# A change to a kernel

A Trainium2 kernel in raw Bass. Each change is traced through the code before it is run; then its result is given, and at the end why.

## The inputs

From the reference program:

~~~python
D_MODEL = 1024
BATCH = 1
SEQ = 512
DEPTH = 1
GRID_W = 64
CTX_LEN = 256
MIX_WIDTH = D_MODEL // 2
HEAD_DIM = 64
GQA_HEADS = MIX_WIDTH // HEAD_DIM
GQA_KV_HEADS = GQA_HEADS // 4
NA_HEADS = MIX_WIDTH // HEAD_DIM
NA_WIN_ROWS = 8
NA_WIN_COLS = 16
FOURIER_WIDTH = MIX_WIDTH
FOURIER_GROUPS = 4
FOURIER_GROUP_DIM = FOURIER_WIDTH // FOURIER_GROUPS
CONV_WIDTH = MIX_WIDTH
CONV_KERNEL = 31
N_BRANCHES = 4
N_EXPERTS = 16
N_EXPERT_GROUPS = 4
EXPERTS_PER_GROUP = N_EXPERTS // N_EXPERT_GROUPS
TOP_K = 2
EXPERT_FF = D_MODEL // 2
Q_BLOCK = 128
ROPE_THETA = 10000.0
EPS = 1e-6
ATTN_SCALE = HEAD_DIM ** -0.5
GQA_Q_WIDTH = GQA_HEADS * HEAD_DIM
GQA_KV_WIDTH = GQA_KV_HEADS * HEAD_DIM
NA_WIDTH = NA_HEADS * HEAD_DIM
PROJ_SIZES = (GQA_Q_WIDTH, GQA_KV_WIDTH, GQA_KV_WIDTH, NA_WIDTH, NA_WIDTH, NA_WIDTH,
              FOURIER_WIDTH, 2 * CONV_WIDTH, N_BRANCHES * D_MODEL)
PROJ_SPLITS = tuple(int(v) for v in np.cumsum(PROJ_SIZES)[:-1])
DEPTH_2 = 2
RET_HEADS = 4
def setup_inputs(seed=0):
    out = dict(first_inputs(seed))
    for name, value in second_inputs(seed + 1).items():
        if name != "x":
            out[name + "_2"] = value
    return out
def setup_inputs(seed=0):
    import zlib
    import numpy as np
    out = dict(_drawn_inputs(seed))
    spreads = {}
    factors = {'norm1_g': 3.274,
     'q_norm_g': 8.0,
     'k_norm_g': 8.0,
     'na_rpb': 8.0,
     'conv_b': 3.572,
     'conv_norm_g': 5.69,
     'attn_norm_w_2': 2.677,
     'ret_norm_w_2': 6.888,
     'dsa_kv_norm_w_2': 8.0,
     'final_norm_w_2': 2.669}
    for name, (base, spread) in spreads.items():
        noise = np.random.default_rng([zlib.crc32(name.encode()), seed]).standard_normal(out[name].shape)
        drawn = base * np.exp(spread * noise) if base else spread * noise
        out[name] = jnp.asarray(drawn.astype(out[name].dtype))
    for name, factor in factors.items():
        out[name] = (out[name] * factor).astype(out[name].dtype)
    return out
~~~

## The kernel

This version passes the check below. Parts that the changes do not touch are left out, as marked.

~~~python
from contextlib import ExitStack
import concourse.bass as bass
from concourse import mybir
import numpy as np
F32 = mybir.dt.float32
F32R = mybir.dt.float32r
I32 = mybir.dt.int32
ALU = mybir.AluOpType
ACT = mybir.ActivationFunctionType
AX = mybir.AxisListType
P = 128
D = 1024
S = 512
# ... lines 14 to 18 left out
UN = 512
# ... lines 20 to 23 left out
NMOD = 4
NLATE = 8
NTAP = 31
PADT = NTAP // 2
# ... lines 28 to 45 left out
V_BMOD, V_N1, V_N2, V_ATT, V_MLP, V_CB, V_CG, V_C, V_CC, V_GF, V_ALL = 0, 48, 56, 64, 80, 96, 100, 104, 112, 120, 128
# ... lines 47 to 50 left out
    def at(self, name, k=1):
        v = self.n.get(name, 0) + k
        for i, adds in self.frames:
            if adds.get(name, 0):
                v = i * adds[name] + v
        return v
# ... lines 57 to 60 left out
    def skip(self, name, k=1):
        self.n[name] = self.n.get(name, 0) + k
# ... lines 63 to 65 left out
        before = dict(self.n)
# ... lines 67 to 95 left out
def program(nc, t, out, turns, only_first=False):
    ctx = ExitStack()
    with ctx:
# ... lines 99 to 102 left out
        sems = Sems(nc, ctx)
# ... lines 104 to 112 left out
        Z = sb("Z", [P, 4, S + 2 * PADT])
        F = sb("F", [P, 2, 512])
# ... lines 115 to 119 left out
        VT = sb("VT", [P, V_ALL])
        MODP = sb("MODP", [P, 52, 2])
        MOD = MODP[:, 4:52, :]
# ... lines 123 to 134 left out
        SM = sb("SM", [P, 4, 32])
# ... lines 136 to 143 left out
        TP = ctx.enter_context(nc.psum_tensor("TPP", [P, 1024], F32))
# ... lines 145 to 201 left out
        WR = Z[:, 0, 0:NK * NEXP].rearrange("p (k e) -> p k e", k=NK)
        ZERO = Z[0:1, 1, 0:64]
# ... lines 204 to 219 left out
        ZF = flat(Z[:])
# ... lines 221 to 261 left out
        BANKS = [f"bank_free{j}" for j in range(4)]
        @block.sync
        def _(sp):
            T = Tally(sp, turns, "sp", {})
            slot = [0]
            def unit(src, n=UN, paused=False):
                s = slot[0]
                slot[0] ^= 1
                sp.wait_ge(sems["w_lo"], T.next("w_lo"))
                if paused:
                    sp.sem_inc(sems["paused"], 1)
                sp.dma_start(W[s][:, :, 0:n], src.rearrange("(k p) n -> p k n", p=P)).then_inc(sems[f"w_landed{s}"], 16)
            def blk(w, col, n=UN, paused=False):
                for r in range(2):
                    unit(w[r * UN:(r + 1) * UN, bass.ds(col, n)], n, paused)
# ... lines 277 to 284 left out
            load(VR[V_N1:V_N2, :], rows(t["norm1_g"][0]), "vec_landed")
            load(VR[V_N2:V_ATT, :], rows(t["norm2_g"][0]), "vec_landed")
# ... lines 287 to 298 left out
            def late_unit(u):
                if u < 2:
                    sp.wait_ge(sems["norm_xn"], NC + NT)
                else:
                    sp.wait_ge(sems["mod_lo"], 2 * NMOD + u - 1)
                load(LATE[u % 2], t["w_mod"][0][u % 2 * UN:(u % 2 + 1) * UN, (NMOD + u // 2) * UN:(NMOD + u // 2 + 1) * UN]
                     .rearrange("(k p) n -> p k n", p=P), f"side_landed{u % 2}")
# ... lines 306 to 315 left out
            w = t["w_in"][0]
            for m in range(6, 8):
                sp.wait_ge(sems["mod_lo"], m - 3)
                mod_unit(m)
            blk(w, 512, 256)
            load(WR, t["w_router"].rearrange("(k p) e -> p k e", p=P), "wr_landed")
            load(RC, t["k_ropec"], "tab_landed")
            load(RS, t["k_ropes"], "tab_landed")
            load(GQ, row(t["q_norm_g"][0], HD), "tab_landed")
            load(GK, row(t["k_norm_g"][0], HD), "tab_landed")
            load(MSK[:], t["k_colmask"], "tab_landed")
            load(CM[:], t["k_reversed"], "tab_landed")
            load(RB[:], row(t["router_bias"], NEXP), "tab_landed")
            sp.wait_ge(sems["rpb_zero"], T.next("rpb_zero"))
            load(rpb_d[:, 0:RPAD], ZERO[:, 0:RPAD], "rpb_stored")
            load(rpb_d[:, RPBS - 64:RPBS], ZERO, "rpb_stored")
            load(rpb_d[:, RPAD:RPBS - 64], t["na_rpb"].rearrange("o h m c -> o (h m c)"), "rpb_stored")
            blk(w, 1280)
            blk(w, 1792)
            blk(w, 0)
            late_unit(0)
            late_unit(1)
            blk(w, 1280)
            blk(w, 512, 256)
            blk(w, 768)
            late_unit(2)
            late_unit(3)
            blk(w, 1792)
            late_unit(4)
            late_unit(5)
            blk(w, 2304)
            late_unit(6)
            late_unit(7)
            sp.wait_ge(sems["norm_tr"], T.next("norm_tr", 2 * NK))
            load(BV[:, 0:4, :], t["k_dft"].rearrange("(k p) s -> p k s", p=P), "fou_landed")
# ... lines 351 to 359 stand in the diff
                sp.wait_ge(sems["side_lo"], T.next("side_lo", 4))
                sp.sem_inc(sems["paused"], 1)
                gate_unit(u, col)
            def heads(count, base, nk, bias=None, before=None, gates=None, first=True, next_bias=None):
                def qk(h, s):
                    for r in range(2):
                        load(QS[s][r * HD:(r + 1) * HD, :], pick(qT_d, h), f"qk_landed{s}")
                        load(KS[s][r * HD:(r + 1) * HD, 0:nk], pick(kT_d, h)[:, 0:nk], f"qk_landed{s}")
                def values(h, s):
                    load(VS[s][:, 0:nk // P, :], pick(v_d, h)[0:nk, :].rearrange("(t p) d -> p t d", p=P), f"head_landed{s}")
                if first:
                    for s in range(2):
                        if before:
                            before(s)
                        qk(base + s, s)
                    for s in range(2):
                        if bias is not None:
                            bias(s, s)
                        values(base + s, s)
                T.skip("head_o", 2)
                def later(i):
                    if gates is not None:
                        next_gates(0, i * 512 + (gates + 512))
                    for s in range(2):
                        sp.wait_ge(sems["head_lo"], T.next("head_lo"))
                        sp.sem_inc(sems["paused"], 1)
                        qk(i * 2 + (base + 2 + s), s)
                    if gates is not None:
                        next_gates(1, i * 512 + (gates + 768))
                    for s in range(2):
                        if bias is None:
                            T.skip("head_nm", NT)
                        else:
                            sp.wait_ge(sems["head_nm"], T.next("head_nm", NT))
                            sp.sem_inc(sems["paused"], 1)
# ... lines 395 to 479 left out
            sp.wait_ge(sems["mod_lo"], 2 * NMOD + 2 * NLATE)
            for u in range(2):
                gate_unit(u, 3840 + 256 * u)
            sp.wait_ge(sems["rpb_stored"], T.at("rpb_stored", 16 * 3))
# ... lines 484 to 491 left out
            heads(8, 8, KEYS, na_bias, gates=3840 + 2048, first=False)
# ... lines 493 to 518 left out
            def experts_weights():
                first = T.at("w_lo", 1)
                T.skip("w_lo", NUNIT)
                expert = {}
                for m, (n, p) in enumerate(UNITS):
                    own = n if p < 4 else n - 1
                    sp.wait_ge(sems["w_lo"], first + m - (0 if m < 2 else 2))
# ... lines 526 to 672 left out
        def _(pe):
# ... lines 674 to 676 left out
            def unit(act, k0, form, n, start, stop, nj=4, ready=None, each=None, cols_at=lambda j: slice(j * P, (j + 1) * P)):
                s = slot[0]
                slot[0] ^= 1
                pe.wait_ge(sems["w_lo"], T.next("w_lo"))
                ah, al = act
                cols = n if form == "T" else ah.shape[2]
                for j in range(nj):
                    if start:
                        pe.wait_ge(sems[BANKS[j]], T.at(BANKS[j]))
                    q = []
                    for k in range(UK):
                        for wp, ap in ((WH, ah), (WL, ah), (WH, al)):
                            if form == "F":
                                q.append((wp[s][:, k, j * P:(j + 1) * P], ap[:, k0 + k, :]))
                            else:
                                q.append((ap[:, k0 + k, cols_at(j)], wp[s][:, k, 0:n]))
                    for a, (lt, rh) in enumerate(q):
                        if ready and j == 0 and a % 3 == 0:
                            pe.wait_ge(sems[ready], T.next(ready))
                        mm = pe.matmul(BK[j][:, 0:cols], lt, rh, start=start and a == 0,
                                       stop=stop and a == len(q) - 1, skip_group_check=True)
                    mm.then_inc(sems["gemm_done"], 4 // nj)
                    if each:
                        each(j)
                if start:
                    for b in BANKS:
                        T.skip(b)
# ... lines 704 to 733 left out
            def blk(act, form, n=UN, nj=4, ready=None):
                unit(act, 0, form, n, True, False, nj, ready)
                unit(act, 4, form, n, False, True, nj, ready)
# ... lines 737 to 745 left out
            def normed_blk(form="F", n=UN, warm=0):
# ... lines 747 to 763 left out
                unit(h, 0, form, n, True, False, ready="norm_lo", each=rest)
# ... lines 765 to 773 left out
            def mod_column(i):
                pe.wait_ge(sems["bank_free0"], T.next("bank_free0"))
                pe.wait_ge(sems["mod_out"], i)
                for j in range(4):
                    mm = pe.transpose(TP[:, j * 4:j * 4 + 4], F[0:4, 0, j * P:(j + 1) * P], IDN[0:4, 0:4])
                mm.then_inc(sems["mod_col"], 1)
            pe.wait_ge(sems["bank_free0"], T.next("bank_free0"))
            for m in range(2 * NMOD):
                pe.wait_ge(sems["mod_lo"], m + 1)
# ... lines 783 to 790 left out
                if m % 2 == 0 and m > 0:
                    mod_column(m // 2 - 1)
            mod_column(NMOD - 1)
            T.skip("bank_free0", -1)
            pe.wait_ge(sems["mod_out"], NMOD)
            pe.wait_ge(sems["norm_xn"], T.next("norm_xn", NC))
            turn("norm", cols_of(CTN), NC, NK)
            blk(cx, "T", 256, 2, "norm_lo")
            pe.wait_ge(sems["norm_xn"], T.next("norm_xn", NT))
            def x_turned(k0):
                def go(j):
                    k = k0 + j
                    if k >= 2:
                        pe.wait_ge(sems["norm_free"], T.next("norm_free"))
                    for i in range(NT):
                        c0 = (k % 2) * 512 + i * P
                        mm = pe.transpose(TP[:, c0:c0 + P], XN[:, i, k * P:(k + 1) * P], IDN[:])
                    mm.then_inc(sems["norm_tr"], 1)
                return go
            unit(cx, 0, "F", UN, True, False, each=x_turned(0))
            unit(cx, 4, "F", UN, False, True, each=x_turned(4))
            pe.wait_ge(sems["norm_free"], T.next("norm_free", 2))
            pe.wait_ge(sems["tm_ready"], T.next("tm_ready"))
            turn("sink", cols_of(TM), NC, 1)
            blk(cx, "T", UN, 2)
            blk(h, "T", ready="norm_lo")
            blk(h, "F")
            pe.wait_ge(sems["tm_ready"], T.next("tm_ready"))
            turn("sink", cols_of(TM), NT, 4)
            blk(h, "T", 256)
            blk(h, "F")
            pe.wait_ge(sems["tm_ready"], T.next("tm_ready"))
            turn("sink", cols_of(TM), NT, 1)
            blk(h, "T")
            halved = lambda j: slice(j // 2 * 256 + j % 2, j // 2 * 256 + 256, 2)
# ... lines 826 to 839 stand in the diff
                pe.wait_ge(sems[b], T.at(b))
            def token_sums(g):
                for j in (0, 2, 1, 3):
                    mm = pe.matmul(FOU[g % 2][:, j % 2 * 512:(j % 2 + 1) * 512], TM[:, j, g * P:(g + 1) * P], BV[:, j, :],
                                   start=j < 2, stop=j >= 2, skip_group_check=True)
                mm.then_inc(sems["fo_a"], 1)
            def feature_sums(g):
                pe.wait_ge(sems["fo_cp"], T.next("fo_cp"))
                if g:
                    pe.wait_ge(sems["fo_o"], T.next("fo_o"))
                for part in range(2):
                    mm = pe.matmul(TP[:, 0:512], DG[:, part * P:(part + 1) * P], F[:, part, :],
                                   start=part == 0, stop=part == 1)
                mm.then_inc(sems["fo_b"], 1)
            token_sums(0)
            token_sums(1)
            for g in range(4):
                feature_sums(g)
# ... lines 858 to 866 stand in the diff
                wh, wl = gblk(GWH[u]), gblk(GWL[u])
                if n % 4 == 0:
                    pe.wait_ge(sems["side_lo"], T.next("side_lo", 4))
                if half == 0:
                    pe.wait_ge(sems["gt_ev"], T.next("gt_ev"))
                for k in range(half * UK, half * UK + UK):
                    for a, (wp, ap) in enumerate(((wh, hH), (wl, hH), (wh, hL))):
                        mm = pe.matmul(BK[1][:, :], wp[:, k, j * P:(j + 1) * P], ap[:, k, :], start=k == 0 and a == 0,
                                       stop=k == NK - 1 and a == 2, skip_group_check=True)
                if half == 1:
                    mm.then_inc(sems["side_mm"], 1)
            def attend(count, loads, keys, PTB, read, eye, beside=None):
                chunks = lambda n: range(0, keys(n % NT), 512)
                def scores(n):
                    s, tt = (n // NT) % 2, n % NT
                    if tt == 0:
                        pe.wait_ge(sems["head_lo"], T.next("head_lo"))
                    nk = keys(tt)
                    for c0 in range(0, nk, 512):
                        c1 = min(nk, c0 + 512)
                        dst = SCS[n % 2][:, c0:c1]
                        pe.matmul(dst, QX[s][:, tt * P:(tt + 1) * P], KX[s][:, c0:c1], start=True, stop=False,
                                  skip_group_check=True)
                        mm = pe.matmul(dst, QX[s][:, tt * P:(tt + 1) * P], KL[s][:, c0:c1], start=False, stop=True,
                                       skip_group_check=True)
                    mm.then_inc(sems["head_s"], 1)
                def turned(n):
                    pe.wait_ge(sems["head_exp"], T.next("head_exp") if read == "head_nm" else T.at("head_exp", 0))
                    for c, c0 in enumerate(chunks(n)):
                        pe.wait_ge(sems["head_ptc"], T.next("head_ptc:free"))
                        bank = (n if len(chunks(n)) == 1 else c) % 2 * 512
                        for k0 in range(c0, min(c0 + 512, keys(n % NT)), P):
                            mm = pe.transpose(TP[:, bank + k0 - c0:bank + k0 - c0 + P], PR[n % 2][:, k0:k0 + P], eye[:])
                        mm.then_inc(sems["head_pt"], 1)
                def values(s, free=True):
# ... lines 902 to 921 left out
                def body(first, last):
                    for n in range(2 * NT):
# ... lines 924 to 928 left out
                        if n == 0 and not first:
# ... lines 930 to 937 left out
                        if n == NT:
                            values(0, not first)
# ... lines 940 to 959 left out
            def mixed_attention(l):
# ... lines 961 to 996 left out
                def product(u, j, bank, k, first, last):
# ... lines 998 to 1001 left out
                    pe.matmul(bank, hH[:, k0, cols], WOH[l][u][:, k, :], start=first, stop=False, skip_group_check=True)
# ... lines 1003 to 1021 left out
                def body(i):
                    first, last = i == 0, i == 5
                    for n in range(2 * NT):
# ... lines 1025 to 1031 left out
                        if n % NT == 0 and not (first and n == 0):
                            values(1 if n == 0 else 0, not first)
# ... lines 1034 to 1125 left out
            def experts():
                first = T.at("w_lo", 1)
# ... lines 1128 to 1140 left out
                def unit_of(m, n, p):
                    pe.wait_ge(sems["w_lo"], first + m)
# ... lines 1143 to 1180 left out
            def layer(l):
# ... lines 1182 to 1191 left out
                def indexed(u):
                    def go(j):
                        index()
                        if j == 3 and IXTURNS[u] == 5:
                            index()
                    return go
# ... lines 1198 to 1214 left out
                def retention(u):
                    def go(j):
                        hd, part = (u * 4 + j) // 5, (u * 4 + j) % 5
                        s = hd % 2
                        if part == 0:
                            pe.wait_ge(sems[f"head_landed{s}"], T.next(f"head_landed{s}", 64))
                        if part < 2:
                            for kt in (2 * part, 2 * part + 1):
                                if part == 1:
                                    pe.wait_ge(sems["ret_d"], T.next("ret_d"))
                                pe.matmul(SC[:, (kt % 2) * 512:(kt % 2) * 512 + S - kt * P], KS[s][0:HD, kt * P:(kt + 1) * P],
                                          QS[s][0:HD, kt * P:S], start=True, stop=True,
                                          skip_group_check=True).then_inc(sems["ret_s"], 1)
                            return
                        if part == 2:
                            pe.wait_ge(sems["ret_d"], T.next("ret_d", 2))
                        for tt in ((0, 1), (2,), (3,))[part - 2]:
                            if hd or tt >= 2:
                                pe.wait_ge(sems["ret_oe"], T.next("ret_oe"))
                            for kt in range(tt + 1):
                                mm = pe.matmul(OBR[tt % 2], RPR[:, kt, (tt - kt) * P:(tt - kt + 1) * P],
                                               VS[s][:, kt, :], start=kt == 0, stop=kt == tt, skip_group_check=True)
                            mm.then_inc(sems["ret_o"], 1)
                    return go
# ... lines 1239 to 1259 left out
                unit(h, 0, "F", UN, True, False, each=index_keys)
                unit(h, 4, "F", UN, False, True, each=latents_turned)
                unit(h, 0, "T", UN, True, False, each=indexed(0))
                unit(h, 4, "T", UN, False, True, each=latent)
                unit(h, 0, "T", UN, True, False, each=indexed(2))
                unit(h, 4, "T", UN, False, True, each=indexed(3))
                unit(h, 0, "F", UN, True, False, each=rotated_turned)
                pe.wait_ge(sems["ix_act"], T.next("ix_act", 2))
                unit(h, 4, "F", UN, False, True, each=retention(0))
                unit(h, 0, "F", UN, True, False, each=retention(1))
                unit(h, 4, "F", UN, False, True, each=retention(2))
                unit(h, 0, "T", UN, True, False, each=retention(3))
                unit(h, 4, "T", UN, False, True, each=retention(4))
# ... lines 1273 to 1286 left out
        def _(act):
# ... lines 1288 to 1296 left out
            def unit(evac=None, more=True, loads=1):
                if more:
                    hi(None, loads)
                T.skip("gemm_done:out", 4)
                if evac is not None:
                    T.skip("gemm_done:out", -4)
                    evac()
                    T.skip("gemm_done:out", 4)
            def blk(evac=None, more=True):
                unit()
                unit(evac, more)
                for b in BANKS:
                    T.skip(b)
            def out(j, nj=4):
                act.wait_ge(sems["gemm_done"], T.at("gemm_done:out", (j + 1) * (4 // nj)))
            def copies(dst, cols=UN, nj=4, ready=None, each=None, scale=None):
                def go():
                    for j in range(nj):
                        out(j, nj)
                        if each:
                            each(j)
                        act.activation(dst(j), BK[j][:, 0:cols], ACT.Copy,
                                       scale=1.0 if scale is None else scale[:, j:j + 1]).then_inc(sems[BANKS[j]], 1)
                    for j in range(nj, 4):
                        act.sem_inc(sems[BANKS[j]], 1)
                    if ready:
                        act.wait_ge(sems[BANKS[nj - 1]], T.at(BANKS[nj - 1]))
                        act.sem_inc(sems[ready], 1)
                return go
# ... lines 1326 to 1395 left out
            for i in range(NMOD):
                norms_in(i)
                for m in (2 * i + 2, 2 * i + 3):
                    if m < 2 * NMOD:
# ... lines 1400 to 1405 left out
            act.wait_ge(sems["mod_out"], NMOD)
# ... lines 1407 to 1416 left out
            act.activation(WRH, WR, ACT.Copy).then_inc(sems["wr_hi"], 1)
            unit(copies(lambda j: ST[s1][:, j, 0:C], C, 4, "st_filled1"), False)
            for b in BANKS:
                T.skip(b)
            def kv_sink(nt, ready):
                vt = flat(ST[0][:, 2:4, :]).rearrange("p (t c) -> p t c", t=8)
                sink("sink", 1, lambda k: ST[0][:, 0, 0:nt * P], nt * P)
                act.activation(vt[:, 0:nt, :], TM[:, 0:nt, P:256], ACT.Copy).then_inc(sems["act_self"], 1)
                act.wait_ge(sems["act_self"], T.next("act_self"))
                act.sem_inc(sems[ready], 1)
            kv_sink(NC, "st_filled0")
            s = begin(STORES_1, "ctx_nv")
            blk(copies(lambda j: ST[0][:, j, :], UN, 2, "st_filled0"))
            blk(copies(lambda j: TM[:, j, :], UN, 4, "tm_in"))
            begin(STORES_1, "nk")
            blk(copies(lambda j: ST[0][:, j, :], UN, 4, "st_filled0"))
            begin(STORES_1, "q")
            sink("sink", 4, lambda k: ST[1][:, k, :])
            act.sem_inc(sems["st_filled1"], 1)
            blk(copies(lambda j: TM[:, j, 0:256], 256, 4, "tm_in"))
            begin(STORES_1, "nq")
            def queries_reversed():
                tiles = lambda ap: ap.rearrange("p (t q) -> p t q", t=NT)
                for j in range(4):
                    out(j)
                    act.activation(tiles(ST[1][:, j, :]), tiles(BK[j])[:, :, ::-1], ACT.Copy).then_inc(sems[BANKS[j]], 1)
                act.wait_ge(sems[BANKS[3]], T.at(BANKS[3]))
                act.sem_inc(sems["st_filled1"], 1)
            blk(queries_reversed)
            begin(STORES_1, "kv")
            kv_sink(NT, "st_filled0")
            begin(STORES_1, "nv")
            blk(copies(lambda j: ST[1][:, j, :], UN, 4, "st_filled1"))
            blk(copies(lambda j: TM[:, j, :], UN, 4, "fou_in"))
            begin(STORES_1, "fourier")
# ... lines 1452 to 1464 stand in the diff
                    act.wait_ge(sems[f"side_landed{u}"], T.next(f"side_landed{u}", 16))
                c = slice(q * 512, (q + 1) * 512)
                act.activation(GWH[u][:, c], GWS[u][:, c], ACT.Copy).then_inc(sems["side_hi"], 1)
            def gates(n, first, more):
                if more or n < 4:
                    gate_hi(1 - n // 4, n % 4)
                if n % 2:
                    b = n // 2 % 2
                    act.wait_ge(sems["side_mm"], T.next("side_mm"))
                    if not first or n >= 4:
                        act.wait_ge(sems[f"gt_stored{b}"], T.next(f"gt_stored{b}", 16))
                    act.activation(F[:, b, :], BK[1], ACT.Copy).then_inc(sems["gt_ev"], 1)
            def attend(count, keys, biased, PTB, beside=None, final=False):
                def rounded(s):
                    act.wait_ge(sems[f"qk_landed{s}"], T.next(f"qk_landed{s}", 64))
                    act.activation(QX[s], QS[s][:], ACT.Copy, scale=1.0 if biased else SCALE)
                    act.activation(KX[s][:, 0:keys(NT - 1)], KS[s][:, 0:keys(NT - 1)], ACT.Copy).then_inc(sems["head_hi"], 1)
                def exponential(n):
                    nk = keys(n % NT)
                    act.wait_ge(sems["head_nm"], T.next("head_nm"))
                    src = SB[n % 2] if biased else SCS[n % 2]
                    act.activation(PR[n % 2][:, 0:nk], src[:, 0:nk], ACT.Exp, bias=NM[:, n % 2:n % 2 + 1],
                                   scale=-1.0 if biased else 1.0,
                                   accum_out=DENA[:, n // NT, n % NT:n % NT + 1]).then_inc(sems["head_exp"], 1)
                def body(last, first=False):
                    for n in range(2 * NT):
                        s, tt = n // NT, n % NT
                        if n + 1 < 2 * NT or not last:
                            exponential((n + 1) % (2 * NT))
                        if tt == 1 and not (last and s == 1):
                            rounded(1 - s)
                        if beside:
                            beside(n, first, not (last and final))
                        if tt == 0:
                            act.wait_ge(sems["head_o"], T.next("head_o:free"))
# ... lines 1500 to 1520 left out
            def mixed_attention(l):
# ... lines 1522 to 1544 left out
                def body(i, first, last):
                    for n in range(2 * NT):
# ... lines 1547 to 1554 left out
                        if first and n == NT:
# ... lines 1556 to 1559 left out
                        if n == 2 and not first:
# ... lines 1561 to 1570 left out
            for u in range(2):
                T.skip(f"side_landed{u}", 16 * NLATE)
# ... lines 1573 to 1578 left out
            def skip_banks():
                for b in BANKS:
                    T.skip(b)
# ... lines 1582 to 1594 left out
            for i in range(4):
                unit()
                skip_banks()
# ... lines 1598 to 1604 left out
                skip_banks()
# ... lines 1606 to 1697 left out
            def layer(l):
                split_direct(NK, hH[:], lambda k: VT[:, V_ATT + l * 8 + k:V_ATT + l * 8 + k + 1])
# ... lines 1700 to 1708 left out
                def indexed(u):
                    def go(j):
                        relu()
                        if j == 3 and IXTURNS[u] == 5:
                            relu()
                    return go
# ... lines 1715 to 1745 left out
                def relus(u):
                    def go():
                        for j in range(4):
                            indexed(u)(j)
                    return go
# ... lines 1751 to 1781 left out
                skip_banks()
# ... lines 1783 to 1804 left out
                split_direct(NK, hH[:], lambda k: VT[:, V_MLP + l * 8 + k:V_MLP + l * 8 + k + 1])
                for hf in range(2):
                    half_square(NT - 1, hf, "x5")
                def chunk(c, last=False):
# ... lines 1809 to 1818 left out
                    skip_banks()
# ... lines 1820 to 1823 left out
                    skip_banks()
# ... lines 1825 to 1844 left out
        def _(v):
# ... lines 1846 to 1849 left out
            link_sem = "dve_self"
            def link(ins):
                ins.then_inc(sems[link_sem], 1)
                v.wait_ge(sems[link_sem], T.next(link_sem))
# ... lines 1854 to 1860 left out
            def unit(evac=None, more=True):
                if more:
                    lo()
                if evac is not None:
                    evac()
                T.skip("gemm_done:out", 4)
            def blk(evac=None, more=True):
                unit()
                unit(evac, more)
                skip_banks()
            def skip_banks():
                for b in BANKS:
                    T.skip(b)
# ... lines 1874 to 1958 left out
            link(v.tensor_copy(VT[:], TP[:, 0:V_ALL]))
            v.tensor_tensor(VT[:, V_ATT:V_ATT + NK], VT[:, V_ATT:V_ATT + NK], VT[:, V_GF:V_GF + NK], ALU.mult)
# ... lines 1961 to 1970 left out
            T.skip("bank_free0", NMOD)
# ... lines 1972 to 1982 left out
                v.tensor_tensor(WL[m % 2][:], MW[MW_AT[m]], WH[m % 2][:].bitcast(F32), ALU.subtract).then_inc(sems["mod_lo"], 1)
            mod_lo(0)
            mod_lo(1)
            for i in range(NMOD):
                norms_in(i)
                for m in (2 * i + 2, 2 * i + 3):
                    if m < 2 * NMOD:
                        mod_lo(m)
                v.wait_ge(sems["mod_col"], T.next("mod_col"))
                v.tensor_reduce(MOD[:, i * 4:i * 4 + 4, :], TP[:, 0:16].rearrange("p (j h m) -> p j m h", h=2, m=2), AX.X,
                                ALU.add).then_inc(sems["mod_out"], 1)
            v.wait_ge(sems["mod_out"], NMOD)
            link(v.tensor_tensor(MOD[:, 0:16, :], MOD[:, 0:16, :], VT[:, V_BMOD:V_BMOD + 16].unsqueeze(2).to_broadcast([P, 16, 2]),
                                 ALU.add))
            for r, m in ((0, 0), (1, 1)):
                ins = v.scalar_tensor_tensor(AF[:, r, :], MOD[:, 8:16, m], 1.0, VT[:, V_N1:V_N2], ALU.add, ALU.mult)
            link(ins)
            lo()
            split("norm", NK, cH, cL, lambda k: AF[:, 1, k:k + 1], lambda k: MOD[:, k, 1:2], C)
# ... lines 2002 to 2006 left out
            skip_banks()
            T.skip("gemm_done:out", 4)
            lo()
            x_split = lambda ks: split("norm", NK, hH[:], hL[:], lambda k: AF[:, 0, k:k + 1], lambda k: MOD[:, k, 0:1], ks=ks)
# ... lines 2011 to 2020 left out
            skip_banks()
            blk()
            def late(u):
                v.wait_ge(sems[f"side_landed{u % 2}"], 16 * (u // 2 + 2))
                acc = LSUM[u // 2]
                for k in range(UK):
                    c = CF[:, 0, u % 2 * UK + k, 0:1]
                    if u % 2 == 0 and k == 0:
                        link(v.tensor_scalar(acc, LATE[0][:, 0, :], c, None, ALU.mult))
                    else:
                        link(v.scalar_tensor_tensor(acc, LATE[u % 2][:, k, :], c, acc, ALU.mult, ALU.add))
                v.sem_inc(sems["mod_lo"], 1)
            def late_columns(first):
                v.wait_ge(sems["mod_col"], T.next("mod_col"))
                c = 16 + 4 * first
                at = 512 + 16 * first
                link(v.tensor_tensor(MOD[:, c:c + 16, 0], TP[:, at:at + 64].rearrange("p (c n) -> p c n", n=4)[:, :, 0],
                                     VT[:, V_BMOD + c:V_BMOD + c + 16], ALU.add))
                v.sem_inc(sems["mod_out"], 1)
            unit()
            unit()
            skip_banks()
            late(0)
            late(1)
            v.wait_ge(sems["tm_in"], T.next("tm_in"))
            unit()
            rms(heads4(TM), NT, 8, GQ)
            unit()
            skip_banks()
            rope(heads4(TM), NT, 8)
            v.sem_inc(sems["tm_ready"], 1)
            blk()
            v.wait_ge(sems["tm_in"], T.next("tm_in"))
            rms(heads4(TM[:, :, 0:P]), NT, 2, GK)
            rope(heads4(TM[:, :, 0:P]), NT, 2)
            v.sem_inc(sems["tm_ready"], 1)
            for u in (2, 4, 6):
                unit()
                late(u)
                unit()
                skip_banks()
                late(u + 1)
            def fourier(g):
                odd = Z[:, 2 + g % 2, 0:512]
                parts = lambda ap: ap.rearrange("p (a k) -> p a k", a=2)
                v.wait_ge(sems["fo_a"], T.next("fo_a"))
                link(v.tensor_copy(odd, FOU[g % 2][:, 512:1024]))
                if g:
                    v.wait_ge(sems["fo_b"], T.at("fo_b", g))
# ... lines 2070 to 2091 stand in the diff
                    nk = keys(NT - 1)
                    v.wait_ge(sems["head_hi"], T.next("head_hi"))
                    v.scalar_tensor_tensor(QX[s][HD:P, :], QS[s][HD:P, :], 1.0 if bias is not None else SCALE,
                                           QX[s][HD:P, :].bitcast(F32), ALU.mult, ALU.subtract)
                    v.tensor_tensor(KL[s][:, 0:nk], KS[s][:, 0:nk], KX[s][:, 0:nk].bitcast(F32),
                                    ALU.subtract).then_inc(sems["head_lo"], 1)
                def top(n, bias):
                    nk = keys(n % NT)
                    if n % NT == 0 and load_incs:
                        v.wait_ge(sems[f"bias_landed{n // NT}"], T.next(f"bias_landed{n // NT}", load_incs))
                    v.wait_ge(sems["head_s"], T.next("head_s"))
                    c = n % 2
                    if bias is None:
                        ins = v.tensor_reduce(NM[:, c:c + 1], SCS[c][:, 0:nk], AX.X, ALU.max, negate=True)
                    else:
                        v.sem_inc(sems["paused"], 1)
                        ins = bias(n // NT, n % NT, SCS[c], SB[c], NM[:, c:c + 1])
                    ins.then_inc(sems["head_nm"], 1)
                def inverse(s):
                    v.wait_ge(sems["head_exp"], T.at("head_exp"))
                    v.reciprocal(RDA[:, s, :], DENA[:, s, :]).then_inc(sems["head_rd"], 1)
                stage_of = lambda i: ST[stage][:, bass.ds(i, 1), :].rearrange("p a q -> p (a q)")
                def factors_in(i):
                    v.wait_ge(sems["inv_pe"], T.next("inv_pe"))
                    link(v.tensor_copy(stage_of(i), BK[1]))
                    v.sem_inc(sems["inv_cp"], 1)
                def put(i):
                    v.wait_ge(sems["head_o"], T.next("head_o", 2))
                    v.tensor_tensor(stage_of(i), BK[0], stage_of(i), ALU.mult).then_inc(sems["head_y"], 1)
                    T.skip("head_y")
                def body(i, first, last, bias, bias_next):
                    for n in range(2 * NT):
                        s, tt = n // NT, n % NT
                        if not (first and n == 0):
                            v.wait_ge(sems["head_exp"], T.next("head_exp"))
                        if n + 1 < 2 * NT or not last:
# ... lines 2128 to 2134 left out
                        if n == 0 and not first:
                            factors_in(i - 1)
                        if n == 1 and not first:
# ... lines 2138 to 2163 left out
            def conv_taps(j0):
                def go(i, n):
                    taps(i, n)
                    if n < 4 or j0 == 0 or not (isinstance(i, int) and i == 3):
                        gate_lo(1 - n // 4, n % 4)
                def taps(i, n):
# ... lines 2170 to 2172 left out
                    for j in (j0, j0 + 1):
                        x, w = Z[:, j, bass.ds(at, S)], CW[:, j, bass.ds(at, 1)]
# ... lines 2175 to 2179 left out
                return go
# ... lines 2181 to 2188 left out
            def mixed_attention(l, chosen, dilated, beside):
# ... lines 2190 to 2233 left out
                def body(i, first, last, bias, bias_next):
                    for n in range(2 * NT):
                        s, tt = n // NT, n % NT
                        if not (first and n == 0):
# ... lines 2238 to 2240 left out
                        if n == 0 and not first:
# ... lines 2242 to 2250 left out
                        if n == 1 and not first:
                            put(i - 1)
                        if n == 3 and not first:
# ... lines 2254 to 2302 left out
            def conv_square():
                for j in range(4):
                    ins = v.tensor_scalar(CU[:, j, :], CU[:, j, :], VT[:, V_CB + j:V_CB + j + 1], None, ALU.add)
# ... lines 2306 to 2312 left out
            def conv_scale():
                for j in range(4):
                    ins = v.scalar_tensor_tensor(CU[:, j, :], CU[:, j, :], VT[:, V_CG + j:V_CG + j + 1], CVR,
# ... lines 2316 to 2322 left out
            def gated(i, hb):
                def go():
                    v.wait_ge(sems["act_ready"], 2 * i + hb + 1)
                    for j in range(4):
                        dst = BV[:, hb * 4 + j, :] if i == 0 else F[:, j % 2, :]
                        out(j)
                        v.tensor_tensor(dst, BK[j], GTS[hb][:, j, :], ALU.mult).then_inc(sems[BANKS[j]], 1)
                        if i:
                            v.wait_ge(sems[BANKS[j]], T.at(BANKS[j]))
                            link(v.tensor_tensor(BV[:, hb * 4 + j, :], BV[:, hb * 4 + j, :], F[:, j % 2, :], ALU.add))
                    v.wait_ge(sems[BANKS[3]], T.at(BANKS[3]))
                    v.sem_inc(sems["side_used"], 1)
                unit(go)
                skip_banks()
# ... lines 2337 to 2353 left out
            def spread(name, c0):
                link(v.tensor_copy(flat(ST[0][:])[:, 0:D].rearrange("p (k c) -> p k c", k=NK),
                                   MOD[:, c0:c0 + NK, 0].unsqueeze(2).to_broadcast([P, NK, P])))
# ... lines 2357 to 2361 left out
            for dst, src in ((flat(ST[0][:])[:, D:2 * D], AF[:, 2, :]), (flat(ST[1][:])[:, 0:D], MOD[:, 24:24 + NK, 0]),
                             (flat(ST[1][:])[:, D:2 * D], MOD[:, 40:40 + NK, 0])):
# ... lines 2364 to 2368 left out
            def add_x(hb):
                def go():
                    for j in range(4):
                        xs = X[:, j, hb * UN:(hb + 1) * UN]
                        out(j)
                        v.scalar_tensor_tensor(xs, BK[j], SQUARE[:, j:j + 1], xs, ALU.mult, ALU.add).then_inc(sems[BANKS[j]], 1)
                return go
            def add_out(hb):
                def go():
                    for j in range(4):
                        xs = X[:, j, hb * UN:(hb + 1) * UN]
                        out(j)
                        v.tensor_tensor(F[:, j % 2, :], BK[j], GB[:, hb * UN:(hb + 1) * UN], ALU.mult).then_inc(
                            sems[BANKS[j]], 1)
                        v.wait_ge(sems[BANKS[j]], T.at(BANKS[j]))
                        link(v.tensor_tensor(xs, xs, F[:, j % 2, :], ALU.add))
                        v.sem_inc(sems["x2"], 1)
                        if hb and j:
                            tile_norm(j - 1, 5 if j == 1 else 1)
                    if hb:
                        tile_norm(3, 1)
                return go
# ... lines 2391 to 2395 left out
            split("norm", NK, hH[:], hL[:], lambda k: AF[:, 2, k:k + 1], lambda k: MOD[:, 24 + k, 0:1])
# ... lines 2397 to 2502 left out
            def hidden(make):
# ... lines 2504 to 2507 left out
                def go():
                    for j in range(4):
                        out(j)
                        if j >= 2:
                            v.wait_ge(sems["hid_lo"], T.next("hid_lo"))
                        make(F[:, j % 2, :], j).then_inc(sems[BANKS[j]], 1)
                        if j:
                            rest(j - 1)
                    rest(3)
                    v.wait_ge(sems["hid_lo"], T.next("hid_lo", 2))
                return go
# ... lines 2519 to 2574 left out
            def gained():
                v.wait_ge(sems["norm_ss"], T.next("norm_ss", 2 * NT))
                first, both, half, work = (SM[:, 3, 4 * r:4 * r + 4] for r in range(4))
                link(v.tensor_scalar(first, SM[:, 0, 0:4], EPS, None, ALU.add))
                link(v.scalar_tensor_tensor(both, first, EPS, SM[:, 1, 0:4], ALU.mult, ALU.add))
                roots(TOKEN, both, half, work)
                factors()
                roots(SM[:, 2, 0:4], first, half, work)
# ... lines 2583 to 2598 left out
            def layer(l):
                split_direct(NK, hH[:], hL[:], lambda k: VT[:, V_ATT + l * 8 + k:V_ATT + l * 8 + k + 1])
# ... lines 2601 to 2692 left out
                skip_banks()
# ... lines 2694 to 2700 left out
                skip_banks()
# ... lines 2702 to 2704 left out
                skip_banks()
# ... lines 2706 to 2710 left out
                skip_banks()
                for u in range(6):
# ... lines 2713 to 2735 left out
                    if u % 2:
                        skip_banks()
# ... lines 2738 to 2743 left out
                split_direct(NK, hH[:], hL[:], lambda k: VT[:, V_MLP + l * 8 + k:V_MLP + l * 8 + k + 1])
# ... lines 2745 to 2747 left out
                def last_sum(hf):
                    def go():
                        for j in range(NT):
                            out(j)
                            xs = X[:, j, hf * UN:(hf + 1) * UN]
                            v.scalar_tensor_tensor(xs, BK[j], SQUARE[:, j:j + 1], xs, ALU.mult, ALU.add).then_inc(
                                sems[BANKS[j]], 1)
                            v.wait_ge(sems[BANKS[j]], T.at(BANKS[j]))
                            v.sem_inc(sems["x4"], 1)
                            if hf == 1 and l == 0:
                                v.sem_inc(sems["norm_xn"], 1)
                                T.skip("norm_xn")
                            if hf == 1 and l == 1:
                                y = root(j, "norm", 5 if j == 0 else 1)
                                if j == 0:
                                    v.wait_ge(sems["gf_landed"], T.next("gf_landed", 16))
                                v.scalar_tensor_tensor(XN[:, j, :], X[:, j, :], y, GF, ALU.mult, ALU.mult).then_inc(
                                    sems["out_ready"], 1)
                    return go
                def chunk(c, last=False):
# ... lines 2768 to 2771 left out
                    for hf in range(2):
                        unit(last_sum(hf) if last else add_x(hf), not last or hf == 0 or l == 0)
                        skip_banks()
# ... lines 2775 to 2844 left out
~~~

## The check

Each version is built for the chip and then run in the instruction-level simulator with its race detector on. The run must end, and the outputs must be finite and agree with the reference within bounds. A version can fail by a data race, a semaphore race, a deadlock, NaN or inf, wrong values, a read of memory that it has not written, or a refusal by the build. The simulator fills memory that was never written with NaN and refuses most reads of bytes that still belong to an earlier tile. The race detector takes semaphore waits and drains, with what follows from them, as order. Queue order serves between TensorE's matmuls and transposes, except in the row-tile case below; on another engine it does not order a compute instruction's write after an earlier compute instruction's read, whatever the distance. It also counts as data races, when nothing orders them, two engines on one PSUM bank and 32-partition quadrant, reads included; two matmuls from different row tiles of one tiling mode into one bank and quadrant; and two Pool instructions in which different Q7 cores both read or both write the same 16 partitions, the cores being counted from each operand's start partition. A wait on an engine's compute instruction covers its earlier compute instructions. Most reads of SBUF or PSUM bytes last written under another tensor's name are refused, padding included.

## Change 1, to the kernel above

~~~diff
--- before.py
+++ after.py
@@ -351,9 +351,12 @@
             sp.wait_ge(sems["st_filled1"], 4)
             load(DG, t["k_dftg"], "fou_landed")
             blk(w, 3328)
-            for u in range(8, 2 * NLATE):
+            unit(w[0:UN, 2816:2816 + UN])
+            for u in range(8, 13):
                 late_unit(u)
-            blk(w, 2816)
+            unit(w[UN:2 * UN, 2816:2816 + UN])
+            for u in range(13, 2 * NLATE):
+                late_unit(u)
             def gate_unit(u, col):
                 load(gblk(GWS[u]), t["w_in"][0][:, bass.ds(col, 256)].rearrange("(k p) c -> p k c", p=P), f"side_landed{u}")
             def next_gates(u, col):
@@ -826,14 +829,18 @@
             unit(h, 0, "T", UN, True, False, cols_at=halved)
             unit(h, 4, "T", UN, False, True, cols_at=halved)
             def late_sums(first):
-                for i in range(first, first + 4):
+                def go(b):
+                    i = first + b
+                    if i == 4:
+                        pe.wait_ge(sems["mod_out"], NMOD + 1)
                     pe.wait_ge(sems["mod_lo"], 2 * NMOD + 2 * (i + 1))
                     for j in range(4):
                         c = 512 + (i * 4 + j) * 4
                         mm = pe.matmul(TP[:, c:c + 4], LSUM[i][:, j * P:(j + 1) * P], ONES, start=True, stop=True,
                                        skip_group_check=True)
-                mm.then_inc(sems["mod_col"], 1)
-            late_sums(0)
+                    if b == 3:
+                        mm.then_inc(sems["mod_col"], 1)
+                return go
             pe.wait_ge(sems["fou_landed"], T.next("fou_landed", 32))
             pe.wait_ge(sems["fou_in"], T.next("fou_in"))
             for b in BANKS:
@@ -858,9 +865,10 @@
                 if g < 2:
                     token_sums(g + 2)
             pe.wait_ge(sems["fo_o"], T.next("fo_o"))
-            blk(h, "F")
-            late_sums(4)
-            blk(h, "F")
+            unit(h, 0, "F", UN, True, False, each=late_sums(0))
+            unit(h, 4, "F", UN, False, True)
+            unit(h, 0, "F", UN, True, False, each=late_sums(4))
+            unit(h, 4, "F", UN, False, True)
             pe.wait_ge(sems["mod_out"], NMOD + 2)
             def gates(n):
                 u, j, half = n // 4, n % 4 // 2, n % 2
@@ -1452,13 +1460,17 @@
             for g in range(4):
                 act.wait_ge(sems["fo_b"], T.next("fo_b"))
                 act.activation(ST[0][:, g, :], TP[:, 0:512], ACT.Copy).then_inc(sems["fo_o"], 1)
+                if g == 1:
+                    unit()
             act.wait_ge(sems["fo_o"], T.next("fo_o", 4))
             act.sem_inc(sems["st_filled0"], 1)
             def conv_gate():
                 for j in range(4):
                     out(j)
                     act.activation(CT[:, j, :], BK[j], ACT.Sigmoid).then_inc(sems[BANKS[j]], 1)
-            blk(conv_gate)
+            unit(conv_gate)
+            for b in BANKS:
+                T.skip(b)
             blk(None, False)
             def gate_hi(u, q):
                 if q == 0:
@@ -2070,22 +2082,27 @@
                 v.tensor_tensor(F[:, :, 0:256], parts(FOU[g % 2][:, 0:512]), parts(odd), ALU.add)
                 v.tensor_tensor(F[:, :, 256:512], parts(FOU[g % 2][:, 0:512]), parts(odd), ALU.subtract).then_inc(
                     sems["fo_cp"], 1)
-            late_columns(0)
             for g in range(4):
                 fourier(g)
-                late(8 + g)
-            for u in range(12, 2 * NLATE):
+                if g < 3:
+                    late(8 + g)
+            unit()
+            for u in range(11, 14):
                 late(u)
-            blk()
-            late_columns(4)
-            link(v.scalar_tensor_tensor(AF[:, 2, :], MOD[:, 32:40, 0], 1.0, VT[:, V_N2:V_N2 + 8], ALU.add, ALU.mult))
+            unit()
+            skip_banks()
+            late_columns(0)
+            late(14)
+            late(15)
+            v.wait_ge(sems["rpb_stored"], T.at("rpb_stored", 16 * 3))
+            link(v.memset(Z[:], 0.0))
             def conv_in():
+                late_columns(4)
+                link(v.scalar_tensor_tensor(AF[:, 2, :], MOD[:, 32:40, 0], 1.0, VT[:, V_N2:V_N2 + 8], ALU.add, ALU.mult))
                 for j in range(4):
                     out(j)
                     v.tensor_tensor(Z[:, j, PADT:PADT + S], BK[j], CT[:, j, :], ALU.mult).then_inc(sems[BANKS[j]], 1)
                 v.wait_ge(sems[BANKS[3]], T.at(BANKS[3]))
-            v.wait_ge(sems["rpb_stored"], T.at("rpb_stored", 16 * 3))
-            link(v.memset(Z[:], 0.0))
             blk(conv_in, False)
             def attend(count, keys, bias, stage, load_incs, other=None, beside=None):
                 def remainders(s):
~~~

### Trace

1. Hunks in the diff's order.
- sync, first hunk: `blk(w, 2816)` is split into two `unit` loads. `late_unit(8..12)` sits between them and `late_unit(13..15)` after. It touches W slots, LATE[0/1], `w_lo`, `mod_lo`, `side_landed0/1`.
- PE, second hunk: `late_sums` becomes a callback `go(b)` that does one `i` per call, and the call before the Fourier part goes. It touches TP columns 512 and up, LSUM, `mod_lo`, `mod_col`, with a new wait on `mod_out`.
- PE, third hunk: the two `blk(h, "F")` become four units, and the two first halves carry `late_sums(0)` and `late_sums(4)`.
- ACT: one `unit()` moves into the Fourier loop at g == 1. `unit(conv_gate)` plus a bank skip replaces `blk(conv_gate)`.
- DVE: `late_columns(0)` moves after the gate units. `late(11..15)` is regrouped around two `unit()` calls. Z's memset moves ahead of `late_columns(4)`, which goes into `conv_in`.

2. Names for the four units: G0, G1 (columns 3328, gate) and V0, V1 (columns 2816, value). Does each engine still keep the same sequence? sync: G0, G1, V0, V1. PE: G0 with sums 0 to 3, G1, V0 with sums 4 to 7, V1. The last `unit` on ACT and DVE has `more` False, so the `hi` or `lo` in unit k serves unit k+1. ACT: `unit()` at g == 1 makes hi(G1), `unit(conv_gate)` makes hi(V0), `blk(None, False)` makes hi(V1). DVE: lo(G1), lo(V0), then lo(V1) inside `blk(conv_in, False)`. Each unit has its pair once.

3. Do the counters agree? ACT's old `blk` was `unit(); unit(evac, more)` and one skip per bank. The new form spreads the same three parts, and between them only `fo_b` and `fo_o` are taken. In `unit(conv_gate)` the tally steps +4, -4, evacuation, +4, so `out(j)` asks for G1's four increments, G0's four being skipped at g == 1. DVE's `unit(); ...; unit(); skip_banks()` is the old `blk()` unrolled. The loop `late(8 + g)` gives 8, 9, 10, then `range(11, 14)` gives 11 to 13, then 14 and 15: each once.

4. Can the sync queue block itself? `late_unit(u)` waits `mod_lo >= 8 + u - 1`. For u = 8 that is 15, lates 0 to 6, all done by the end of the loop over (2, 4, 6). V0's load needs the old slot user G0 split; lo(G0) is in the last `unit()` of that loop, before the Fourier part. u = 10 needs 17, late 8, which follows fourier(0). u = 12 needs 19, late 10, which follows fourier(2). Then V1 reuses G1's slot and needs lo(G1), in the `unit()` right after fourier(3). DVE does not need V1 or late 13 before that point.

5. Next trips. late(11) and late(12) use loads queued ahead of V1, whose issue does not depend on late(13). late(13) needs `late_unit(13)`: `mod_lo >= 20`, late 11 done, and V1 issued after lo(G1). Both precede it on DVE. `late_unit(14)` needs 21, late 12; `late_unit(15)` needs 22, late 13. DVE reaches late(14) after both. The waits `16 * (u // 2 + 2)` count the loads of one parity in order, and a later load of that parity is issued only after the earlier late was counted, so two loads in flight never share a count.

6. Does ACT at g == 1 stall the Fourier loop? hi(G1) needs G1's W load, queued before V0, and the WH slot of the last Fourier projection unit, whose products were evacuated under `fou_in`. Neither waits on fourier(2). PE can issue `token_sums(3)` and `feature_sums(2)` meanwhile and waits on `fo_o` of g = 1, already given. No cycle.

7. PE through G0: `late_sums(0)` asks `mod_lo` 10, 12, 14, 16, that is lates 0 to 7, all done before fourier(0) on DVE. So G0 ends and `mod_col` rises once at b == 3. ACT then makes hi(V0), DVE makes lo(V0) and enters `late_columns(0)`. G1's weights are ready before that. No PE step up to G1 needs `late_columns(0)`.

8. PE through V0: b = 0 waits `mod_out >= NMOD + 1` and `mod_lo` 18; b = 1 asks 20, b = 2 asks 22, b = 3 asks 24. DVE reaches `late_columns(0)`, late(14), late(15) without needing V0 finished: lo(V0) came before and lo(V1) comes after. Then lo(V1) needs hi(V1), which waits for the slot of G1, and for G1's products. `late_columns(4)` runs in `conv_in` after lo(V1), so V1 can start and `mod_col` is already on its way. PE's wait for `NMOD + 2` is after V1. This closes without a cycle.

9. Could PSUM collide? The sums write TP columns 512 to 639, the second TP bank; `feature_sums` and ACT's copy use 0 to 511, the first. DVE reads 512 to 575 in `late_columns(0)`. The next PE write there is i = 4, and `pe.wait_ge(sems["mod_out"], NMOD + 1)` follows the linked read. Without it the old order through `fo_cp` would be gone; the new line replaces it. The last read, in `conv_in`, is covered by `NMOD + 2`. The Trainium skill's PSUM page makes a bank and quadrant, not an address, the unit of conflict, and these waits cover the bank.

10. Do the small products disturb the open GEMM groups? They use `start=True`, which clears written-bits over their own bank only, as the PSUM page says. BK's partial sums between G0 and G1 lie in other banks, as `feature_sums` into TP while FOU lives agrees. Each small matmul is a complete group. `mm` is local to `go` and defined before `then_inc`.

11. Z: fourier(3) writes and reads `Z[:, 3]` on DVE; the memset comes after the linked late(11) to late(15), so a wait covers the reads. `rpb_stored` still guards ZERO. The memset is linked before `conv_in` writes. Successive `odd` slots are separated by late links: fourier(2) reuses slot 2 after late(8) and late(9).

12. Did any lifetime grow? LSUM[0..3] now lives through the Fourier part. CT may now be written by `conv_gate` while late(12..15) still read LATE: formerly G1's split followed late(15). Z's memset may now precede the reads of LSUM[4..7]. The places of LSUM, LATE, ONES and CT are in omitted lines. LSUM has eight 512-wide pieces, 4096 words, more than Z's 4 x 542 = 2168, so it cannot all lie in Z. Nothing printed shows an overlap; this stays the residual risk.

13. AF row 2 and MOD 32 to 47 are finished later than before, yet still before `conv_in` ends and under the same links. MOD's write in `late_columns(4)` precedes the AF read by a link. The printed readers come far later.

14. Weighing: no count, cycle or bank fault is found. The riskiest new access is the i = 4 write into the TP bank that DVE reads, closed by the wait on `NMOD + 1`. Unseen overlaps of LATE, CT and LSUM leave some doubt about a data race. The forecast is a pass.

Verdict before the run: it passes the check (chance of passing: 75 in 100).

### Result

The version passed the check.

## Why change 1 passed

A near version failed with a data race:

~~~text
PsumBankConflict: PSUM bank conflict (core 0): PE WRITE(TPP) and the earlier DVE READ(TPP) both use PSUM bank 7, partitions 0-31, and nothing orders them: the earlier instruction is DVE instruction #227 and engine PE is only synchronized with DVE instructions through #226.
Prior Instruction I-15646 : DVE TensorTensor wait:S[mod_col]>=5 out=[dt.float32@MODP_set+40:[[104, 128], [2, 16]]] in=[dt.float32@TPP_set+512:[[1024, 128], [4, 16]], dt.float32@VT_set+16:[[128, 128], [1, 16]]] op=AluOpType.add  update:S[dve_self]++1
[cut]
~~~

From that version to this one:

~~~diff
--- before.py
+++ after.py
@@ -832,4 +832,6 @@
                 def go(b):
                     i = first + b
+                    if i == 4:
+                        pe.wait_ge(sems["mod_out"], NMOD + 1)
                     pe.wait_ge(sems["mod_lo"], 2 * NMOD + 2 * (i + 1))
                     for j in range(4):
~~~

The place that could most easily break is PSUM bank 7. `late_columns(0)` on DVE reads `TP[:, at:at + 64]` from column 512, and the i = 4 products on PE next write `TP[:, c:c + 4]` from column 576: other columns, the same bank. Before the change, that read stood ahead of the Fourier loop, so PE's later waits on DVE covered it. The change puts it after the two `unit()` calls, and PE, after `unit(h, 4, "F", UN, False, True)`, can reach i = 4 while the read is pending. The wait `mod_lo` >= 18 only needs the lates up to late(9), long done.

What holds it is `if i == 4:` with `pe.wait_ge(sems["mod_out"], NMOD + 1)`: `late_columns` links the read and then does `v.sem_inc(sems["mod_out"], 1)`, so the fifth count follows the read.

The near version differs only in lacking those two lines. Its message shows a DVE TensorTensor reading `TPP_set+512` into `MODP_set+40` (MOD columns 16 on), after `mod_col` >= 5, with PE ordered only through the instruction before it. That read is the one in `late_columns(0)`; the PE write is likely the i = 4 product, since the printed message does not name it. The bank and quadrant rule comes from the check and the PSUM page.

On a chip. No chip run of this version is shown, and a pass in the simulator leaves that open.

The trace in hindsight. Step 9 decided it: it named the bank, the DVE read, the i = 4 write and the `NMOD + 1` wait, and the near run confirms that wait is needed. Step 12's "formerly G1's split followed late(15)" holds on step 2's count: the last `unit()` of u = 6 makes lo(G0), and before the change the `blk()` after late(15) made lo(G1) and lo(V0). Step 12's doubt over LSUM, LATE and CT rested on left-out lines; the pass settles it for the simulator.

To carry over. When a PSUM read is moved later past other work, find the next write by another engine into the same bank and quadrant, even at other columns, and check for a wait that follows that read.
